# A change to a kernel

A Trainium2 kernel in Tile. Each change is traced through the code before it is run; then its result is given, and at the end why.

## The inputs

From the reference program:

~~~python
D_MODEL = 1024
BATCH = 1
SEQ = 256
DEPTH = 2
CTX_LEN = 256
GRID_W = 64
D_MIX = D_MODEL
RW_WIDTH = D_MIX // 2
RW_HEAD = 64
RW_HEADS = RW_WIDTH // RW_HEAD
RW_DECAY_RANK = 64
RW_A_RANK = 64
RW_V_RANK = 32
RW_G_RANK = 128
RW_GN_EPS = 64e-5
GLA_WIDTH = D_MIX - RW_WIDTH
GLA_HEADS = 4
GLA_DV = GLA_WIDTH // GLA_HEADS
GLA_DK = GLA_DV // 2
GLA_KW = GLA_HEADS * GLA_DK
GLA_GATE_RANK = 16
GLA_GATE_NORM = 16.0
GLA_CHUNK = 64
GLA_CONV = 3
GLA_NORM_EPS = 1e-5
D_FF = 2816
N_EXPERTS = 8
TOP_K = 2
N_DENSE = (DEPTH + 1) // 2
N_MOE = DEPTH // 2
NORM_EPS = 1e-6
RW_COLS = 3 * RW_WIDTH + 2 * RW_DECAY_RANK + 2 * RW_A_RANK + RW_G_RANK
GLA_QKV = 2 * GLA_KW + GLA_WIDTH
GLA_COLS = GLA_QKV + GLA_WIDTH + 2 * GLA_GATE_RANK
N_IN = RW_COLS + GLA_COLS
RW_SPLITS = [RW_WIDTH, 2 * RW_WIDTH, 3 * RW_WIDTH, 3 * RW_WIDTH + 2 * RW_DECAY_RANK, 3 * RW_WIDTH + 2 * RW_DECAY_RANK + 2 * RW_A_RANK]
kernel_name = 'hymba_rwkv7_gla_moe_prefix_dit'
~~~

The reference program's inputs, by name, type and shape:

~~~text
x: float32 [1, 256, 1024]
c: float32 [1, 1024]
ctx: float32 [1, 256, 1024]
c_ctx: float32 [1024]
ada_w: float32 [2, 1024, 6144]
ada_b: float32 [2, 6144]
norm_mix_pre: float32 [2, 1024]
norm_mix_post: float32 [2, 1024]
norm_ffn_pre: float32 [2, 1024]
norm_ffn_post: float32 [2, 1024]
w_in: float32 [2, 1024, 3488]
shift_mu: float32 [2, 1920]
rw_w_up: float32 [2, 2, 64, 512]
rw_w0: float32 [2, 2, 512]
rw_a_up: float32 [2, 2, 64, 512]
rw_a0: float32 [2, 2, 512]
rw_k_k: float32 [2, 512]
rw_k_a: float32 [2, 512]
rw_r_k: float32 [2, 8, 64]
rw_g_up: float32 [2, 128, 512]
rw_gn_w: float32 [2, 512]
rw_gn_b: float32 [2, 512]
rw_v_down: float32 [1, 512, 32]
rw_v_up: float32 [1, 32, 512]
rw_v0: float32 [1, 512]
gla_conv: float32 [2, 3, 1024]
gla_a_up: float32 [2, 2, 16, 256]
gla_a_b: float32 [2, 2, 256]
gla_gn_w: float32 [2, 512]
w_out: float32 [2, 1024, 1024]
ffn_w_gate: float32 [1, 1024, 2816]
ffn_w_up: float32 [1, 1024, 2816]
ffn_w_down: float32 [1, 2816, 1024]
moe_router: float32 [1, 1024, 8]
moe_w_gate: float32 [1, 8, 1024, 2816]
moe_w_up: float32 [1, 8, 1024, 2816]
moe_w_down: float32 [1, 8, 2816, 1024]
~~~

## The kernel

This version passes the check below. Parts that the changes do not touch are left out, as marked.

~~~python
import math
from contextlib import ExitStack
import numpy as np
import concourse.bass as bass
from concourse import mybir
F32 = mybir.dt.float32
F32R = mybir.dt.float32r
U32 = mybir.dt.uint32
I32 = mybir.dt.int32
AF = mybir.ActivationFunctionType
ALU = mybir.AluOpType
PSUM = bass.MemoryType.PSUM
X = mybir.AxisListType.X
P = 128
D = 1024
KB = 8
T = 512
DFF = 2816
NE = 8
L2 = 2
C = 64
PIECE = 2048
HALF = 1024
FILL_GLA = 2
RW_ROUNDS, RW_MID, RW_FRONT = 16, (6, 16), (0, 13)
ORDER = ([("gl", b) for b in (12, 2, 0, 4, 5, 3, 1, 6, 7, 8, 9, 10, 11)] +
         [("rw", b) for b in (14, 12, 13, 8, 9, 10, 11, 4, 0, 5, 1, 6, 2, 7, 3)])
FGROUPS = [(0, 8), (8, 15), (15, 22)]
FFN_END = 24 + 24 + 14 + 4 + 22 + 24
SCRATCH = {"vfirst": (P, 4, T), "rx": (P, 8, 256), "nsc": (2, 64, 1024), "tsc": (2, 64, 1024)}
DECAY = -math.exp(-0.5)
VEC = {}
_o = 0
for _n, _w in [("ada_b", 48), ("norm_mix_pre", 8), ("norm_mix_post", 8), ("norm_ffn_pre", 8),
               ("norm_ffn_post", 8), ("shift_mu", 15), ("rw_a0", 8), ("rw_k_k", 4), ("rw_k_a", 4),
               ("rw_r_k", 4), ("rw_gn_w", 4), ("rw_gn_b", 4), ("rw_v0", 4), ("gla_conv", 24), ("gla_gn_w", 4)]:
    VEC[_n] = (_o, _w)
    _o += _w
NVEC = _o
MID = {}
_o = 0
for _n, _w in [("w_up", 1024), ("a_up", 1024), ("g_up", 512)]:
    MID[_n] = (_o, _w)
    _o += _w
NMID = _o
MID2 = {}
_o = 0
for _n, _w in [("gla_up", 512), ("v_down", 128), ("v_up", 512)]:
    MID2[_n] = (_o, _w)
    _o += _w
NMID2 = _o
CST = {}
_o = 0
for _n, _w in [("ident", 128), ("ident2", 64), ("bones", 128), ("rmask", 256), ("tri65", 260), ("tri", 128),
               ("gmask", 256), ("stri", 128), ("iota", 128), ("smask", 6), ("sel", 2), ("eidx", 8), ("eye16", 256)]:
    CST[_n] = (_o, _w)
    _o += _w
NCST = _o
def constants():
    c = np.zeros((P, NCST), np.float32)
    def put(name, a):
        o, w = CST[name]
        c[:, o:o + w] = np.asarray(a, np.float32).reshape(P, w)
# ... lines 64 to 69 left out
    before = [s[:, None] < t[None], s[:, None] > t[None]]
# ... lines 71 to 73 left out
    half = np.stack([q < C, q >= C], 1)[:, :, None]
# ... lines 75 to 77 left out
    same = q[:, None] // C == q[None] // C
# ... lines 79 to 88 left out
def body(tc, nc, A, dbg=None):
    es = ExitStack()
    te, ve, sc, gp, sy = nc.tensor, nc.vector, nc.scalar, nc.gpsimd, nc.sync
    mm = te.matmul
    NR = 3
    cp = es.enter_context(tc.tile_pool(name="cp", bufs=1))
    wp = es.enter_context(tc.tile_pool(name="wp", bufs=2))
    pp = es.enter_context(tc.tile_pool(name="pp", bufs=2, space=PSUM))
    cnt = [0]
    def mark(s):
        if dbg is not None:
            dbg.append((nc.next_id(), s))
    def nm(s):
        cnt[0] += 1
        return f"{s}{cnt[0]}"
    def ps(tag):
        return pp.tile([P, 512], F32, tag=tag, name=nm("ps_" + tag))
    def pool(name, side="left"):
        return tc.tile_pool(name=nm(name), bufs=1, side=side)
    cst = cp.tile([P, NCST], F32, name="cst")
    vec = cp.tile([P, L2 * NVEC], F32, name="vec")
    K16 = cp.tile([P, 4], U32, name="k16")
    cc = cp.tile([P, KB, 2], F32, name="cc")
# ... lines 112 to 115 left out
    def K(name, a=0, b=None):
        o, w = CST[name]
        return cst[:, o + a:o + (w if b is None else b)]
    def V(l, name, a=0, b=None):
        o, w = VEC[name]
        o += l * NVEC
        return vec[:, o + a:o + (w if b is None else b)]
    ident, ident2, bones = K("ident"), K("ident2"), K("bones")
    ones = cp.tile([P, P], F32, name="ones")
    ve.memset(ones, 1.0)
    eps = {}
    for e in (1e-6, 64e-5, 1e-5):
        eps[e] = cp.tile([P, 1], F32, name=nm("eps"))
        ve.memset(eps[e], e)
    def bc(ap, n):
        return bass.AP(tensor=ap.tensor, offset=ap.offset, ap=[*ap.ap, [0, n]])
    def bcm(ap, n):
        a = ap.ap
        return bass.AP(tensor=ap.tensor, offset=ap.offset, ap=[a[0], [0, n], *a[1:]])
    def run(g):
        for _ in g:
            pass
    def where(g):
        while g.gi_yieldfrom is not None:
            g = g.gi_yieldfrom
        return f"{g.gi_code.co_name}:{g.gi_frame.f_lineno}"
    def steps(g, n):
        for _ in range(n):
            if dbg is not None and g.gi_frame is not None:
                dbg.append((nc.next_id(), "~" + where(g)))
            if next(g, g) is g:
                return False
        return True
    def chained(*gens):
        for g in gens:
            yield from g
    def interleave(*gens, fill=None, rate=1):
        gens = list(gens)
        while gens:
            gens = [g for g in gens if steps(g, 1)]
            if fill is not None:
                steps(fill, rate)
    def weave(rounds, *lanes, fill=None, nfill=0):
        lanes = [[g, n, a, e, 0] for g, n, a, e in lanes if g is not None]
        if fill is not None:
            lanes.append([fill, nfill, 0, rounds, 0])
        for i in range(rounds):
            for x in lanes:
                g, n, a, e, done = x
                want = min(n, max(0, math.ceil(n * (i + 1 - a) / (e - a))))
                steps(g, want - done)
                x[4] = max(done, want)
        for x in lanes:
            if x[0] is not fill:
                run(x[0])
    pieces = []
    class Stream:
        def __init__(self):
            self.raw, self.done = [], []
            self.i = 0
            self.sp = None
            self.nhi = 2
            self.limit = 1 << 30
        def load(self, upto):
            while len(self.raw) < min(upto, len(pieces)):
                src, n, split = pieces[len(self.raw)]
                t = wp.tile([P, PIECE], F32, tag="raw", name=nm("raw"), bufs=NR)
                sy.dma_start(t[:, :n], src)
                self.raw.append(t)
        def split(self, upto):
            while len(self.done) < min(upto, 2 * len(pieces)):
# ... lines 187 to 193 left out
                hi = self.sp.tile([P, HALF], F32R, tag="hi", name=nm("hi"), bufs=self.nhi)
                lo = self.sp.tile([P, HALF], F32R, tag="lo", name=nm("lo"), bufs=self.nhi)
# ... lines 196 to 198 left out
        def ahead(self, k, n):
            upto = k + 1
            while upto < min(k + n, self.limit, 2 * len(pieces)) and pieces[k // 2][2] and pieces[upto // 2][2]:
                upto += 1
            self.split(upto)
            self.load(k // 2 + NR)
        def take(self):
            k = self.i
            self.i += 1
            self.split(k + 1)
            r = self.done[k]
            self.done[k] = None
            if k % 2:
                self.raw[k // 2] = None
            return r
        def half(self):
            self.ahead(self.i, 2)
            return self.take()
        def get(self):
            self.ahead(self.i, self.nhi)
            a = self.take()
            b = self.take()
            return (a[0], b[0]), (a[1], b[1])
# ... lines 222 to 243 left out
    W = Stream()
    def dense(out, hl, off, stride, xh, xl, nk, n0, n1):
        hs, ls = hl
        for k in range(nk):
            o = off + k * stride
            h, lo, o = hs[o // HALF], ls[o // HALF], o % HALF
            for j, (w, x) in enumerate(((h, xh), (h, xl), (lo, xh))):
                mm(out, w[:, o:o + P], x[:, k, n0:n1], start=(k == 0 and j == 0), stop=(k == nk - 1 and j == 2))
    def dense_steps(out, w, xh, xl, n0):
        hi, lo = w
        for k in range(KB):
            o = slice(k * P, k * P + P)
            for j, (a, x) in enumerate(((hi, xh), (hi, xl), (lo, xh))):
                mm(out, a[:, o], x[:, k, n0:T], start=(k == 0 and j == 0), stop=(k == KB - 1 and j == 2))
            if k % 2:
                yield
    mods = [cp.tile([P, 48, 2], F32, name=f"mods{l}") for l in range(L2)]
    gsc = [[cp.tile([P, KB, 2], F32, name=f"gsc{l}{i}") for i in range(4)] for l in range(L2)]
    silc = cp.tile([P, KB, 32], F32, name="silc")
    csg = cp.tile([P, KB, 2], F32, name="csg")
# ... lines 264 to 266 left out
    def ada(l, i0, i1, tag="acc"):
        for i in range(i0, i1):
            raw = W.get()[0][0]
            pt = ps(tag)
            for kk in range(2):
                for q in range(4):
                    k = 2 * q + kk
                    mm(pt[32 * q:32 * q + 32, :256], silc[:, k, :], raw[:, k * 256:k * 256 + 256],
                       start=(kk == 0), stop=(kk == 1), tile_position=(0, 32 * q))
            row = wp.tile([P, 256], F32, tag="arow", name=nm("arow"), bufs=2)
            sc.copy(row, pt[:, :256])
            yield
            pt2 = ps(tag)
            for b in range(2):
                mm(pt2[:, 2 * b:2 * b + 2], row[:, b * P:b * P + P], K("sel"), start=True, stop=True)
            ve.tensor_tensor(mods[l][:, 2 * i:2 * i + 2, :], pt2[:, 0:4].rearrange("p (a b) -> p a b", b=2),
                             bc(V(l, "ada_b", 2 * i, 2 * i + 2), 2), ALU.add)
            if i % 4 == 3:
                c = i // 4
                m = mods[l][:, 8 * c:8 * c + 8, :]
                if c in (1, 4):
                    n = V(l, "norm_mix_pre" if c == 1 else "norm_ffn_pre")
                    ve.scalar_tensor_tensor(gsc[l][0 if c == 1 else 2], m, 1.0, bc(n, 2), ALU.add, ALU.mult)
                if c in (2, 5):
                    n = V(l, "norm_mix_post" if c == 2 else "norm_ffn_post")
                    ve.tensor_tensor(gsc[l][1 if c == 2 else 3], m, bc(n, 2), ALU.mult)
            yield
    SEG = [(0, 256, 1), (256, 512, 0)]
    def rstd_of(src, n0, tp, tag="acc"):
        n = T - n0
        pt = ps(tag)
        for k in range(KB):
            sq = tp.tile([P, T], F32, tag="xn", name=nm("nsq"), bufs=2)
            sc.activation(sq[:, :n], src[:, k, n0:T], AF.Square)
            mm(pt[:, :n], ones, sq[:, :n], start=(k == 0), stop=(k == KB - 1))
        r = tp.tile([P, T], F32, tag="rstd", name=nm("rstd"), bufs=1)
        sc.activation(r[:, :n], pt[:, :n], AF.Ln, bias=eps[1e-6], scale=1.0 / D)
        sc.activation(r[:, :n], r[:, :n], AF.Exp, scale=-0.5)
        return r
    def norm_mod(l, which, res, n0, hh, hl, tp, keep=None):
# ... lines 307 to 310 left out
        for k in range(KB):
            xn = tp.tile([P, T], F32, tag="xn", name=nm("xn"), bufs=2)
            ve.tensor_tensor(xn[:, :n], res[:, k, n0:T], r[:, :n], ALU.mult)
            h = keep[:, k, :] if keep is not None else tp.tile([P, T], F32, tag="h", name=nm("h"), bufs=1)
# ... lines 315 to 321 left out
    def add_out(l, which, m, res, n0, tp, dst=None):
        dst = res if dst is None else dst
        n = T - n0
        r = rstd_of(m, n0, tp)
        g = gsc[l][2 * which + 1]
        for k in range(KB):
            t = tp.tile([P, T], F32, tag="xn", name=nm("xn"), bufs=2)
            ve.tensor_tensor(t[:, :n], m[:, k, n0:T], r[:, :n], ALU.mult)
            for (a, b, q) in SEG:
                if a >= n0:
                    ve.scalar_tensor_tensor(dst[:, k, a:b], t[:, a - n0:b - n0], g[:, k, q:q + 1], res[:, k, a:b],
                                            ALU.mult, ALU.add)
    def gla_pair(l, n0, hp, M2, gab, q_, gk, gv, gad, og, tp):
        tb0 = n0 // P
        lg = tp.tile([P, 1024], F32, tag="lg", name=nm("lg")).rearrange("p (b d c) -> p b d c", b=4, d=2)
        vt = tp.tile([P, 4, 2, P], F32, tag="vt", name=nm("vt"))
        gu = M2("gla_up")[0:32, :].rearrange("p (d h c) -> p d h c", d=2, h=2)[:, :, hp, :]
        ga = gab.rearrange("p (d h c) -> p d h c", d=2, h=2)[:, :, hp, :]
        for t2 in range(2):
            z = ps("pa")
# ... lines 342 to 344 left out
            zt = tp.tile([P, 2, 2, P], F32, tag="ta", name=nm("zt"), bufs=2)
            na = tp.tile([P, 2, 2, P], F32, tag="tb", name=nm("na"), bufs=1)
# ... lines 347 to 352 left out
            pt = ps("pa")
# ... lines 354 to 359 left out
        E = tp.tile([P, 1024], F32, tag="E", name=nm("gE")).rearrange("p (d b c s) -> p d b c s", d=2, b=4, c=2)
        Ei = tp.tile([P, 1024], F32, tag="Ei", name=nm("gEi")).rearrange("p (d b c s) -> p d b c s", d=2, b=4, c=2)
        for par in range(2):
            rows = slice(par * C, par * C + C)
            lp_ = ps("pa")
# ... lines 365 to 372 left out
        qd = tp.tile([P, 2, T], F32, tag="qd", name=nm("qd"))
        ki = tp.tile([P, 2, T], F32, tag="ki", name=nm("ki"))
        pl = tp.tile([P, 2, 8], F32, tag="pl", name=nm("pl"))
# ... lines 376 to 381 left out
        ke = tp.tile([P, 1024], F32, tag="lg", name=nm("ke")).rearrange("p (d t) -> p d t", d=2)
# ... lines 383 to 386 left out
        att = tp.tile([P, 1024], F32, tag="E", name=nm("att")).rearrange("p (e b t) -> p e b t", e=2, b=4)
        nb = 4 - tb0
        for e in range(2):
            rows = slice(e * C, e * C + C)
            for d in range(2):
                pt = ps("pa")
# ... lines 393 to 401 left out
                else:
                    t = tp.tile([P, 4, P], F32, tag="ta", name=nm("am"), bufs=2)
# ... lines 404 to 406 left out
        S = [tp.tile([P, 1024], F32, tag=("Ei", "S")[d], name=nm("S")).rearrange("p (c t) -> p c t", c=8) for d in range(2)]
        order = [list(range(8)), [3, 2, 1, 0, 7, 6, 5, 4]]
        for n in range(0, 8, 2):
            pt = ps("pa")
# ... lines 411 to 413 left out
            kt = tp.tile([P, 2, P], F32, tag="kt", name=nm("kt"), bufs=2)
# ... lines 415 to 433 left out
        for e in range(2):
# ... lines 435 to 446 left out
            sq = tp.tile([P, T], F32, tag="ta", name=nm("sq"), bufs=2)
            rs = tp.tile([P, T], F32, tag="tb", name=nm("rs"), bufs=1)
            sc.activation(sq[:, :w], pt[:, :w], AF.Square)
            yield
            pn = ps("pa")
# ... lines 452 to 458 left out
    NB = 16
    nsc, tsc = A["nsc"], A["tsc"]
    def image(t, b, q):
        return bass.AP(tensor=t.tensor, offset=t.offset + (b % 2) * C * 1024 + q * NB * (1024 + 1),
                       ap=[[C, 16], [1024, NB], [1, NB]])
    def rwkv_front(l, b, X, tp):
        p, seg = b // 2, b % 2
        need_y = l == 0 or seg == 1
        M, w0b, a0h, fs, wag, v = X["M"], X["w0b"], X["a0h"], X["fs"], X["wag"], X["v"]
        r, k2 = X["r"][:, p, :], X["k2"][:, p, :, :]
        s0 = seg * 256
        tok = slice(s0, s0 + 256)
        def c4(ap):
            return ap.rearrange("p (c s) -> p c s", s=C)
        z = ps("pa")
        for i in range(2):
            mm(z[:, i * 256:i * 256 + 256], wag[:, 0, s0 + i * P:s0 + i * P + P], M("w_up", p * 256, p * 256 + 256),
               start=True, stop=True)
        sg = tp.tile([P, 2, 256], F32, tag="sg", name=nm("sg"))
        ve.tensor_tensor(sg, z.rearrange("p (b c) -> p b c", b=2), bcm(w0b[:, p * 256:p * 256 + 256], 2), ALU.add)
        sc.activation(sg, sg, AF.Tanh, scale=0.5)
        yield
        az = ps("pa")
        for d in range(2):
            mm(az[:, d * 256:d * 256 + 256], M("a_up", p * 256 + d * P, p * 256 + d * P + P), wag[:, 1, tok],
               start=True, stop=True)
        th = tp.tile([P, 2, 256], F32, tag="th", name=nm("th"))
        ve.tensor_scalar(sg, sg, 1.0, None, ALU.add)
        for d in range(2):
            sc.activation(th[:, d, :], az[:, d * 256:d * 256 + 256], AF.Tanh, scale=0.5,
                          bias=a0h[:, d * 4 + p:d * 4 + p + 1])
        yield
        E = tp.tile([P, 2, 4, 65], F32, tag="E", name=nm("E"))
        Ei = tp.tile([P, 2, 4, C], F32, tag="Ei", name=nm("Ei"))
        F = tp.tile([P, 2, 2, 256], F32, tag="F", name=nm("F"))
        for d in range(2):
            lt = ps("pa")
# ... lines 496 to 498 left out
            j = 4 * d + p
            ve.tensor_scalar(F[:, d], th, fs[:, j:j + 1], fs[:, 8 + j:9 + j], ALU.mult, ALU.add)
            l4 = lt[:, 0:260].rearrange("p (c s) -> p c s", s=65)
            sc.activation(E[:, d], l4, AF.Exp)
            sc.activation(Ei[:, d], l4[:, :, 1:65] if d == 0 else l4[:, :, 0:64], AF.Exp, scale=-1.0)
            yield
        arl = tp.tile([P, 2, 4, 2, C], F32, tag="arl", name=nm("arl"), bufs=3)
        bk = tp.tile([P, 2, 4, 2, C], F32, tag="bk", name=nm("bk"))
        def both(t):
            return bcm(c4(t), 2)
        def shifted(o0, o1):
            return bass.AP(tensor=E.tensor, offset=E.offset + o0, ap=[E.ap[0], [260 + o1 - o0, 2], [65, 4], [1, C]])
        for e in range(2):
            h = slice(e * C, e * C + C)
            gp.tensor_tensor(arl[h, :, :, 0, :], both(k2[:, e, tok])[h], shifted(0, 1)[h], ALU.mult)
        for i in range(2):
            ve.tensor_tensor(F[:, i], F[:, i], bcm(k2[:, i, tok], 2), ALU.mult)
            yield
            ve.tensor_tensor(bk[:, :, :, i, :], F[:, i].rearrange("p d (c s) -> p d c s", s=C), Ei, ALU.mult)
            yield
        if need_y:
            ve.tensor_tensor(arl[:, :, :, 1, :], both(r[:, tok]), shifted(1, 0), ALU.mult)
            yield
        Pt = tp.tile([P, 2, 4], F32, tag="Pt", name=nm("Pt"), bufs=3)
        for d in range(2):
            sc.copy(Pt[:, d, :], E[:, d, :, 64 if d == 0 else 0])
        AX = tp.tile([P, 2, 4, 2, C], F32, tag="AX", name=nm("AX"), bufs=3)
        AY = tp.tile([P, 2, 4, 2, C], F32, tag="AY", name=nm("AY"), bufs=3)
        n = 2 if need_y else 1
        for d in range(2):
            xp, yp = ps("pa"), ps("pa")
            for c in range(4):
                o = slice(c * P, c * P + n * C)
                for h, q in ((slice(0, C), xp), (slice(C, P), yp)):
                    mm(q[:, o], bk[h, d, c].rearrange("p a b -> p (a b)"),
# ... lines 534 to 539 left out
        Nt = tp.tile([P, 4, C], F32, tag="Nt", name=nm("Nt"))
# ... lines 541 to 546 left out
        XT = tp.tile([P, 2, 4, C], F32, tag="XT", name=nm("XT"), bufs=3)
        YT = tp.tile([P, 2, 4, C], F32, tag="YT", name=nm("YT"), bufs=3)
        for d in range(2):
            pt = ps("pa")
# ... lines 551 to 556 left out
        Nl = tp.tile([64, NB, NB], F32, tag="Nl", name=nm("Nl"))
        Tl = tp.tile([64, NB, NB], F32, tag="Tl", name=nm("Tl"))
        tmp = tp.tile([64, NB, NB], F32, tag="Tt", name=nm("Tt"))
# ... lines 560 to 568 left out
        if need_y:
            bt = tp.tile([P, 256], F32, tag="bt", name=nm("bt"))
# ... lines 571 to 575 left out
            if p not in X["bo"]:
                X["bo"][p] = tp.tile([P, T], F32, tag="bo", name=nm("bo"), bufs=2)
            pb = ps("pa")
            mm(pb[:, 0:256], bones, bt, start=True, stop=True)
            ve.tensor_tensor(X["bo"][p][:, tok], pb[:, 0:256], v[:, p, tok], ALU.mult)
        yield
    def rwkv_mid(l, b, X, tp):
        p, seg = b // 2, b % 2
        AX, AY, XT, YT, arl, Pt = X["front"].pop(b)
        v = X["v"]
        s0 = seg * 256
        Q = tp.tile([P, 2, 4, C], F32, tag="Q", name=nm("Q"), bufs=2)
        R = tp.tile([P, 2, 4, C], F32, tag="R", name=nm("R"), bufs=2)
# ... lines 589 to 595 left out
        ux = tp.tile([P, 2, 4, C], F32, tag="ux", name=nm("ux"), bufs=2)
        uy = tp.tile([P, 2, 4, C], F32, tag="uy", name=nm("uy"), bufs=2)
# ... lines 598 to 606 left out
        def prod(le, lo, re, ro):
            a, b = ps("pb"), ps("pb")
            for d in range(2):
                for c in range(4):
                    o = slice((d * 4 + c) * C, (d * 4 + c) * C + C)
                    mm(a[0:C, o], le(d, c), re(d, c), start=True, stop=True)
                    mm(b[C:P, o], lo(d, c), ro(d, c), start=True, stop=True)
            return [t[h].rearrange("p (d c s) -> p d c s", d=2, s=C) for t, h in ((a, slice(0, C)), (b, slice(C, P)))]
        def halves(t, u=None):
            u = t if u is None else u
            return (lambda d, c: (t, u)[d][0:C, d, c, :]), (lambda d, c: (t, u)[d][C:P, d, c, :])
        def cut(x, d):
            return x.rearrange("p c (q m s) -> p c q m s", q=2, m=2)[:, :, :, d, :]
# ... lines 620 to 622 left out
        Ym = tp.tile([P, 2, 4, C], F32, tag="Ym", name=nm("Ym"))
# ... lines 624 to 637 left out
        Ym = tp.tile([P, 2, 4, C], F32, tag="Ym", name=nm("Ym"))
# ... lines 639 to 646 left out
        for d in range(2):
            W = (R, Q)[d]
# ... lines 649 to 654 left out
    def rwkv_chain(l, b, X, tp):
        p, seg = b // 2, b % 2
        AX, AY, XT, YT, ux, uy, Wm, arl, Pt = X["mid"].pop(b)
        need_y = l == 0 or seg == 1
        if seg == 0:
            Sh = tp.tile([P, 2, 4, C], F32, tag="Sh", name=nm("Sh"), bufs=2)
            gp.memset(ux[0:C, :, 0:4:3, :], 0.0)
            gp.memset(uy[C:P, :, 0:4:3, :], 0.0)
        else:
            Sh = X["S"][p]
        def at(t, i, h=slice(0, P), s=None):
            b = t[h]
            st = t.ap[1][0]
            cs = t.ap[2][0]
            return bass.AP(tensor=b.tensor, offset=b.offset + i * cs, ap=[b.ap[0], [st + (3 - 2 * i) * cs, 2], *(
                [[1, C]] if s is None else s)])
        for i in range(4):
# ... lines 672 to 681 left out
            Rs = tp.tile([P, 2, C], F32, tag="Rs", name=nm("Rs"), bufs=2)
# ... lines 683 to 692 left out
            if seg == 0 or i < 3:
# ... lines 694 to 701 left out
                else:
                    X["S"][p] = tp.tile([P, 2, 4, C], F32, tag="Sh", name=nm("Sh"), bufs=2)
# ... lines 704 to 707 left out
                else:
                    t = tp.tile([P, 2, C], F32, tag="tS", name=nm("tS"), bufs=2)
# ... lines 710 to 726 left out
        s0 = seg * 256
        y = X["y"][:, p, s0:s0 + 256]
        sc.copy(y[0:C], a[0:C, 0:256])
        sc.copy(y[C:P], b[C:P, 0:256])
        if seg == 1:
            X["post"].append(p)
    def rwkv_post(l, p, X, tp):
        M, wag = X["M"], X["wag"]
        bo = X["bo"][p]
        n0 = 0 if l == 0 else 256
        n = T - n0
        y = X["y"][:, p, n0:]
        pm = ps("acc")
        mm(pm[:, :n], bones, y, start=True, stop=True)
        dv = tp.tile([P, T], F32, tag="dv", name=nm("dv"))
        sq = tp.tile([P, T], F32, tag="sq", name=nm("sq"))
        ve.scalar_tensor_tensor(dv[:, :n], pm[:, :n], -1.0 / C, y, ALU.mult, ALU.add)
        sc.activation(sq[:, :n], dv[:, :n], AF.Square)
        yield
        pv_ = ps("acc")
        mm(pv_[:, :n], bones, sq[:, :n], start=True, stop=True)
        sc.activation(sq[:, :n], pv_[:, :n], AF.Ln, scale=1.0 / C, bias=eps[64e-5])
        sc.activation(sq[:, :n], sq[:, :n], AF.Exp, scale=-0.5)
        ve.tensor_tensor(dv[:, :n], dv[:, :n], sq[:, :n], ALU.mult)
        yield
        ve.tensor_scalar(dv[:, :n], dv[:, :n], V(l, "rw_gn_w", p, p + 1), V(l, "rw_gn_b", p, p + 1), ALU.mult, ALU.add)
        ve.tensor_tensor(dv[:, :n], dv[:, :n], bo[:, n0:], ALU.add)
        pg = ps("acc")
        mm(pg[:, :n], M("g_up", p * P, p * P + P), wag[:, 2, n0:], start=True, stop=True)
        ve.scalar_tensor_tensor(y, pg[:, :n], 0.5, dv[:, :n], ALU.mult, ALU.mult)
        yield
    def mixing(l, hctx):
        n0 = 0 if l == 0 else 256
# ... lines 760 to 762 left out
        pv = lp.tile([P, 15 * 7 + 32], F32, name=f"pv{l}")
        og = lp.tile([P, 4, T], F32, name=f"og{l}")
        wag = lp.tile([P, 3, T], F32, name=f"wag{l}")
        v = lp.tile([P, 4, T], F32, name=f"v{l}")
        k2 = lp.tile([P, 4, 2, T], F32, name=f"k{l}")
        r = lp.tile([P, 4, T], F32, name=f"r{l}")
# ... lines 769 to 772 left out
        a0h, kah, kac, fs = pv[:, 105:113], pv[:, 113:117], pv[:, 117:121], pv[:, 121:137]
# ... lines 774 to 783 left out
        mid2 = glt.tile([P, NMID2], F32, name=f"mid2{l}")
        gab = glt.tile([P, 512], F32, name=f"gab{l}")
        q_ = glt.tile([P, 2, T], F32, name=f"q{l}")
        gk = glt.tile([P, 2, T], F32, name=f"gk{l}")
        gv = glt.tile([P, 4, T], F32, name=f"gv{l}")
        gad = glt.tile([32, T], F32, name=f"gad{l}")
        gp.dma_start(mid2, A["mid2"][l])
        gp.dma_start(gab, bass.AP(tensor=A["gab"].tensor, offset=l * 512, ap=[[0, P], [1, 512]]))
        def M2(name, a=0, b=None):
            o, w = MID2[name]
            return mid2[:, o + a:o + (w if b is None else b)]
        def shift_mix(pt, b, dst, s0):
            sc.activation(dst[:, s0:], pt[:, s0:], AF.Copy, scale=pv[:, 90 + b:91 + b])
            def acc(o, i, j):
                ve.scalar_tensor_tensor(o, i, pv[:, 15 * j + b:15 * j + b + 1], o, ALU.mult, ALU.add)
# ... lines 799 to 807 left out
        def conv_silu(pt, b, dst, s0):
            w = [V(l, "gla_conv", 8 * j + b, 8 * j + b + 1) for j in range(3)]
            t = hp.tile([P, T], F32, tag="xn", name=nm("cv"), bufs=2)
            sc.activation(t[:, s0:], pt[:, s0:], AF.Copy, scale=w[1])
            t2 = t[:, s0:].rearrange("p (a b) -> p a b", b=256)
            p2 = pt[:, s0:].rearrange("p (a b) -> p a b", b=256)
            ve.scalar_tensor_tensor(t2[:, :, 1:], p2[:, :, :-1], w[0], t2[:, :, 1:], ALU.mult, ALU.add)
            ve.scalar_tensor_tensor(t2[:, :, :-1], p2[:, :, 1:], w[2], t2[:, :, :-1], ALU.mult, ALU.add)
            th = hp.tile([P, T], F32, tag="h", name=nm("th"), bufs=1)
            sc.activation(th[:, s0:], t[:, s0:], AF.Tanh, scale=0.5)
            ve.scalar_tensor_tensor(dst[:, s0:], th[:, s0:], 1.0, t[:, s0:], ALU.add, ALU.mult)
# ... lines 819 to 837 left out
        def residual():
            vt = hp.tile([P, T], F32, tag="h", name="vt", bufs=1)
            pt = ps("pa")
# ... lines 841 to 845 left out
            for i in range(4):
                vf = hp.tile([P, T], F32, tag="xn", name=nm("vf"), bufs=2)
                sy.dma_start(vf, vfirst[:, i, :])
                pt = ps("pa")
                mm(pt, M2("v_up", P * i, P * i + P), vt, start=True, stop=True)
                t = hp.tile([P, T], F32, tag="rstd", name=nm("vs"), bufs=1)
# ... lines 852 to 856 left out
        if l == 1:
            pv0 = hp.tile([P, 4], F32, name="pv0")
# ... lines 859 to 863 left out
        fill = project(ORDER[13:])
# ... lines 865 to 871 left out
        else:
            run(residual())
        gls.close()
        hclose()
        mark(f"rwkv{l}")
        rp = left.enter_context(pool("rp"))
        mid = rp.tile([P, NMID], F32, name=f"mid{l}")
        w0b = rp.tile([P, 1024], F32, name=f"w0b{l}")
        gp.dma_start(mid, A["mid"][l])
        gp.dma_start(w0b, bass.AP(tensor=A["w0"].tensor, offset=l * 1024, ap=[[0, P], [1, 1024]]))
        y = rp.tile([P, 4, T], F32, name=f"y{l}")
        def M(name, a=0, b=None):
            o, w = MID[name]
            return mid[:, o + a:o + (w if b is None else b)]
        def kk_norm():
            for i in range(4):
                s = tp.tile([P, T], F32, tag="dv", name=nm("ks"))
                t = tp.tile([P, T], F32, tag="sq", name=nm("kt"))
                ve.tensor_scalar(s, k2[:, i, 1, :], V(l, "rw_k_k", i, i + 1), None, ALU.mult)
                sc.activation(t, s, AF.Square)
                pt = ps("pa")
                mm(pt, bones, t, start=True, stop=True)
                ve.tensor_scalar(t, pt, 1e-24, None, ALU.max)
                sc.activation(t, t, AF.Ln)
                sc.activation(t, t, AF.Exp, scale=-0.5)
                ve.tensor_tensor(k2[0:C, i, 0, :], s[0:C], t[0:C], ALU.mult)
                sc.copy(k2[C:P, i, 0, :], k2[C:P, i, 1, :])
                ve.tensor_tensor(k2[C:P, i, 1, :], s[C:P], t[C:P], ALU.mult)
                yield
        with pool("rw", "right") as tp:
            S = dict(M=M, w0b=w0b, a0h=a0h, fs=fs, wag=wag, r=r, k2=k2, v=v, y=y,
                     front={}, lanes={}, mid={}, S={}, bo={}, post=[])
            if l == 0:
                z = tp.tile([P, 512], F32, tag="Ym", name="zero")
                gp.memset(z, 0.0)
                for i in range(2):
                    for e in range(2):
                        sy.dma_start(tsc[i, :, e * 512:e * 512 + 512], z[e * C:e * C + C, :])
            run(kk_norm())
            sc.activation(wag[:, 0, :], wag[:, 0, :], AF.Tanh)
            sc.activation(wag[:, 2, n0:], wag[:, 2, n0:], AF.Tanh, scale=0.5)
            ve.tensor_scalar(wag[:, 2, n0:], wag[:, 2, n0:], 1.0, None, ALU.add)
            fill = chained(ada(0, 8, 24), ada(1, 0, 24)) if l == 0 else None
            run(rwkv_front(l, 0, S, tp))
            interleave(rwkv_front(l, 1, S, tp), fill=fill, rate=1)
            run(rwkv_mid(l, 0, S, tp))
            post = None
            for b in range(8):
                front = rwkv_front(l, b + 2, S, tp) if b < 6 else None
                half = rwkv_mid(l, b + 1, S, tp) if b < 7 else None
                chain = rwkv_chain(l, b, S, tp)
                weave(RW_ROUNDS, (chain, 16, 0, RW_ROUNDS), (half, 8, RW_MID[0], RW_MID[1]),
                      (front, 17, RW_FRONT[0], RW_FRONT[1]), (post, 3, 0, RW_ROUNDS), fill=fill, nfill=11)
                post = rwkv_post(l, S["post"].pop(), S, tp) if S["post"] else None
            run(post)
            if fill is not None:
                run(fill)
        return y, og, left
    vfirst = A["vfirst"]
    def out_proj(l, y, og, res, n0, tp):
        mark(f"out{l}")
        n = T - n0
        oh = tp.tile([P, KB, n], F32R, name=nm("oh"))
        ol = tp.tile([P, KB, n], F32R, name=nm("ol"))
        m = tp.tile([P, KB, T], F32, name=nm("m"))
# ... lines 937 to 948 left out
    def ffn(l, res, dst):
        mark("ffn")
        with pool("fh", "right") as hp:
            hh = hp.tile([P, KB, T], F32R, name="fhh")
            hl = hp.tile([P, KB, T], F32R, name="fhl")
            m = hp.tile([P, KB, T], F32, name="fm")
            norm_mod(l, 1, res, 0, hh, hl, hp)
            for g, (a, b) in enumerate(FGROUPS):
                ah, al = [], []
                for i in range(a, b):
# ... lines 959 to 962 left out
                    s = hp.tile([P, T], F32, tag="xn", name=nm("s"), bufs=2)
                    sc.activation(s, pg, AF.Silu)
                    ve.tensor_tensor(s, s, pu, ALU.mult)
                    ah.append(hp.tile([P, T], F32R, tag="ah", name=nm("ah"), bufs=9))
                    al.append(hp.tile([P, T], F32R, tag="al", name=nm("al"), bufs=9))
# ... lines 968 to 982 left out
    def moe(l, res):
        mark("moe")
        n0 = 256
        ms = ExitStack()
        mp = ms.enter_context(pool("mp", "right"))
        acc = mp.tile([P, KB, T], F32, name="macc")
        G = mp.tile([P, 2, NE, P], F32R, name="G")
        GT = mp.tile([P, NE, 256], F32R, name="GT")
        wsl = mp.tile([P, NE], F32, name="wsl")
        th = mp.tile([P, 2, D], F32R, name="tokh")
        tl = mp.tile([P, 2, D], F32R, name="tokl")
        comb = mp.tile([P, 2, NE], F32, name="comb")
        pos = mp.tile([P, 2, NE], F32, name="pos")
        sel = mp.tile([P, 2, NE], F32, name="sel")
        cnti = mp.tile([P, NE + 1], I32, name="cnti")
        with pool("mh", "right") as hp:
            h = hp.tile([P, KB, 256], F32, name="mh")
            rt = hp.tile([P, KB, NE], F32, name="router")
            gp.dma_start(rt, A["router"])
            norm_mod(l, 1, res, n0, None, None, hp, keep=h)
            lg = hp.tile([P, 2, NE], F32, name="lg")
# ... lines 1004 to 1011 left out
                    pt = ps("pa")
# ... lines 1013 to 1019 left out
            for i in range(2):
                m_ = hp.tile([P, 2], F32, name=nm("m"))
                s_ = hp.tile([P, 2, NE], F32, name=nm("s"))
                f_ = hp.tile([P, 2], F32, name=nm("f"))
                o_ = hp.tile([P, 2, NE], F32, name=nm("o"))
# ... lines 1025 to 1031 left out
                if i == 0:
                    l2 = hp.tile([P, 2, NE], F32, name="lg2")
                    ve.scalar_tensor_tensor(l2, o_, -3.0e38, lg, ALU.mult, ALU.add)
                    lg = l2
            e2 = hp.tile([P, 2], F32, name="e2")
            w1 = hp.tile([P, 2], F32, name="w1")
            t_ = hp.tile([P, 2, NE], F32, name="t_")
# ... lines 1039 to 1054 left out
            cf = hp.tile([P, NE + 1], F32, name="cf")
# ... lines 1056 to 1058 left out
        def slots(e, base, gt, g, w, tp):
            gf = [tp.tile([P, P], F32, tag="gf", name=nm("gf"), bufs=4) for _ in range(2)]
            for tb in range(2):
                if base:
                    p_ = tp.tile([P, 1], F32, tag="p_", name=nm("p_"), bufs=2)
# ... lines 1064 to 1068 left out
            pt = ps("pa")
# ... lines 1070 to 1072 left out
            pw = ps("pa")
# ... lines 1074 to 1076 left out
        def gather(e, g, tp, n=2):
            out = []
            for x, nme in ((th, "gh"), (tl, "gl")):
                o = tp.tile([P, KB, P], F32R, tag=nme, name=nm(nme), bufs=n)
                for q in range(2):
                    pt = ps("pa")
# ... lines 1083 to 1092 left out
                pt = ps("pa")
# ... lines 1094 to 1104 left out
        def expert(e, gh, gl, w, gt, tp, get, first):
            pd = [ps("pc"), ps("pc")]
            for c in range(11):
# ... lines 1108 to 1116 left out
                s = tp.tile([P, 256], F32, tag="es", name=nm("es"), bufs=2)
# ... lines 1118 to 1122 left out
                a_h = tp.tile([P, 256], F32R, tag="eah", name=nm("eah"), bufs=2)
                a_l = tp.tile([P, 256], F32R, tag="eal", name=nm("eal"), bufs=2)
# ... lines 1125 to 1133 left out
            yh = tp.tile([P, D], F32R, tag="yh", name=nm("yh"), bufs=1)
            yl = tp.tile([P, D], F32R, tag="yl", name=nm("yl"), bufs=1)
# ... lines 1136 to 1150 left out
        with tc.If(over > P):
            with pool("mo", "right") as tp:
                for e in range(NE):
                    ce = nc.values_load(cnti[0:1, e:e + 1], min_val=0, max_val=256)
                    with tc.If(ce > P):
                        g2 = tp.tile([P, 2, P], F32R, tag="g2", name=nm("g2"))
                        gt2 = tp.tile([P, 256], F32R, tag="gt2", name=nm("gt2"))
                        w2 = tp.tile([P, 1], F32, tag="w2", name=nm("w2"))
# ... lines 1159 to 1161 left out
                        def get():
                            t = tp.tile([P, PIECE], F32, tag="oraw", name=nm("oraw"), bufs=1)
                            sy.dma_start(t, A["moe"][e, i_[0]])
                            i_[0] += 1
                            hs, ls = [], []
                            for a in range(0, PIECE, PIECE // 2):
                                b = a + PIECE // 2
                                hs.append(tp.tile([P, PIECE // 2], F32R, tag="ohi", name=nm("ohi"), bufs=2))
                                ls.append(tp.tile([P, PIECE // 2], F32R, tag="olo", name=nm("olo"), bufs=2))
                                sc.copy(hs[-1], t[:, a:b])
                                ve.tensor_tensor(ls[-1], t[:, a:b], hs[-1], ALU.subtract)
                            return hs, ls
# ... lines 1174 to 1177 left out
    with tc.manual_schedule():
        state = {}
        def h_first(l):
# ... lines 1181 to 1184 left out
            hh = hp.tile([P, KB, T], F32R, name="hh0")
            hl = hp.tile([P, KB, T], F32R, name="hl0")
            with pool("ra") as ra:
                res = ra.tile([P, KB, T], F32, name="res0")
# ... lines 1189 to 1191 left out
            def close():
                hs.close()
                sp.close()
# ... lines 1195 to 1198 left out
        res = rb.tile([P, KB, T], F32, name="res")
# ... lines 1200 to 1208 left out
        res1 = ls.enter_context(pool("ra")).tile([P, KB, T], F32, name="res1")
# ... lines 1210 to 1212 left out
        def h_second(l):
# ... lines 1214 to 1219 left out
            hh = hp.tile([P, KB, T], F32R, name="hh1")
            hl = hp.tile([P, KB, T], F32R, name="hl1")
# ... lines 1222 to 1225 left out
            def close():
                hs.close()
                sp.close()
# ... lines 1229 to 1232 left out
        res = rb.tile([P, KB, T], F32, name="res")
# ... lines 1234 to 1246 left out
def pack(i):
    a = {n: np.asarray(x) for n, x in i.items()}
    def feat(x):
        return np.swapaxes(x.reshape(*x.shape[:-1], -1, P), -1, -2)
    def blocks(w):
        k, m = w.shape[-2:]
        w = w.reshape(*w.shape[:-2], k // P, P, m // P, P)
        return np.swapaxes(w, -4, -2)
    c = np.ascontiguousarray
    o = {}
    xc = np.concatenate([a["ctx"][0], a["x"][0]], 0)
    o["xc"] = c(xc.T.reshape(KB, P, T).transpose(1, 0, 2))
    o["cc"] = c(np.stack([feat(a["c"][0]), feat(a["c_ctx"])], -1))
    src = dict(a, rw_r_k=a["rw_r_k"].reshape(L2, 512), rw_v0=np.concatenate([np.zeros_like(a["rw_v0"]), a["rw_v0"]], 0))
    vec = [feat(src[n].reshape(L2, -1)) for n in VEC]
    o["vec"] = c(np.concatenate(vec, -1).transpose(1, 0, 2).reshape(P, L2 * NVEC))
    mid = np.zeros((L2, P, NMID), np.float32)
    mid2 = np.zeros((L2, P, NMID2), np.float32)
    def put(dst, at, n, x):
        s, w = at[n]
        dst[:x.shape[0], s:s + w] = x.reshape(x.shape[0], w)
    for l in range(L2):
        for n in ("w_up", "a_up"):
            x = np.zeros((2, C, 4, 2, P), np.float32)
            for d in range(2):
                x[d, :, :, d, :] = a["rw_" + n][l, d].reshape(C, 4, P)
            put(mid[l], MID, n, x.reshape(P, 1024))
        put(mid[l], MID, "g_up", a["rw_g_up"][l])
        g = np.zeros((32, 512), np.float32)
        g[:16, :256], g[16:, 256:] = a["gla_a_up"][l]
        put(mid2[l], MID2, "gla_up", g)
    put(mid2[1], MID2, "v_down", a["rw_v_down"][0].reshape(4, P, 32).transpose(1, 0, 2).reshape(P, P))
    put(mid2[1], MID2, "v_up", np.concatenate([a["rw_v_up"][0]] * 4, 0))
    o["mid"], o["mid2"] = mid, mid2
    o["w0"] = c(a["rw_w0"].reshape(L2, 2, 4, P).transpose(0, 2, 1, 3).reshape(L2, 1024))
    o["gab"] = c(a["gla_a_b"].reshape(L2, 512))
    o["ada"] = c(a["ada_w"].reshape(L2, KB, P, 24, 256).transpose(0, 3, 2, 1, 4).reshape(L2, 24, P, PIECE))
    w = a["w_in"]
    w = np.concatenate([w, np.zeros((L2, D, 27 * P + P - w.shape[2]), np.float32)], -1)
    b = blocks(w)
    b = b[:, [n + (15 if k == "gl" else 0) for k, n in ORDER]]
# ... lines 1288 to 1307 left out
def kernel(**inputs):
# ... lines 1309 to 1313 left out
    aps = {n: nc.dram_tensor(n, x.shape, mybir.dt.from_np(x.dtype), kind="ExternalInput").ap() for n, x in arrays.items()}
    for n, s in SCRATCH.items():
        aps[n] = nc.dram_tensor(n, s, F32).ap()
    aps["out"] = nc.dram_tensor("out", (P, KB, 256), F32, kind="ExternalOutput").ap()
# ... lines 1318 to 1323 left out
~~~

## The check

Each version is built for the chip and then run in the instruction-level simulator with its race detector on. The run must end, and the outputs must be finite and agree with the reference within bounds. A version can fail by a data race, a semaphore race, a deadlock, NaN or inf, wrong values, a read of memory that it has not written, or a refusal by the build. The simulator fills memory that was never written with NaN and refuses most reads of bytes that still belong to an earlier tile. Tile gives a tile its slot at its first write; tiles of one tag take their slots in the order in which the code first writes them, while other ready work may be reordered; a deadlock over slots is found when the kernel is built.

## Change 1, to the kernel above

~~~diff
--- before.py
+++ after.py
@@ -22,7 +22,7 @@
 PIECE = 2048
 HALF = 1024
 FILL_GLA = 2
-RW_ROUNDS, RW_MID, RW_FRONT = 16, (6, 16), (0, 13)
+RW_ROUNDS, RW_PAIRS, RW_MID, RW_FRONT = 16, (0, 7), (4, 14), (6, 16)
 ORDER = ([("gl", b) for b in (12, 2, 0, 4, 5, 3, 1, 6, 7, 8, 9, 10, 11)] +
          [("rw", b) for b in (14, 12, 13, 8, 9, 10, 11, 4, 0, 5, 1, 6, 2, 7, 3)])
 FGROUPS = [(0, 8), (8, 15), (15, 22)]
@@ -37,12 +37,6 @@
     VEC[_n] = (_o, _w)
     _o += _w
 NVEC = _o
-MID = {}
-_o = 0
-for _n, _w in [("w_up", 1024), ("a_up", 1024), ("g_up", 512)]:
-    MID[_n] = (_o, _w)
-    _o += _w
-NMID = _o
 MID2 = {}
 _o = 0
 for _n, _w in [("gla_up", 512), ("v_down", 128), ("v_up", 512)]:
@@ -464,7 +458,14 @@
     def rwkv_front(l, b, X, tp):
         p, seg = b // 2, b % 2
         need_y = l == 0 or seg == 1
-        M, w0b, a0h, fs, wag, v = X["M"], X["w0b"], X["a0h"], X["fs"], X["wag"], X["v"]
+        if seg == 0:
+            X["up"][p] = tp.tile([P, 768], F32, tag="up", name=nm("up"), bufs=2)
+            sy.dma_start(X["up"][p][:, 0:512], A["up"][l, p])
+            w0 = A["w0"]
+            sy.dma_start(X["up"][p][:, 512:768], bass.AP(tensor=w0.tensor, offset=w0.offset + (l * 4 + p) * 256,
+                                                         ap=[[0, P], [1, 256]]))
+        up = X["up"][p]
+        a0h, fs, wag = X["a0h"], X["fs"], X["wag"]
         r, k2 = X["r"][:, p, :], X["k2"][:, p, :, :]
         s0 = seg * 256
         tok = slice(s0, s0 + 256)
@@ -472,15 +473,15 @@
             return ap.rearrange("p (c s) -> p c s", s=C)
         z = ps("pa")
         for i in range(2):
-            mm(z[:, i * 256:i * 256 + 256], wag[:, 0, s0 + i * P:s0 + i * P + P], M("w_up", p * 256, p * 256 + 256),
+            mm(z[:, i * 256:i * 256 + 256], wag[:, 0, s0 + i * P:s0 + i * P + P], up[:, 0:256],
                start=True, stop=True)
         sg = tp.tile([P, 2, 256], F32, tag="sg", name=nm("sg"))
-        ve.tensor_tensor(sg, z.rearrange("p (b c) -> p b c", b=2), bcm(w0b[:, p * 256:p * 256 + 256], 2), ALU.add)
+        ve.tensor_tensor(sg, z.rearrange("p (b c) -> p b c", b=2), bcm(up[:, 512:768], 2), ALU.add)
         sc.activation(sg, sg, AF.Tanh, scale=0.5)
         yield
         az = ps("pa")
         for d in range(2):
-            mm(az[:, d * 256:d * 256 + 256], M("a_up", p * 256 + d * P, p * 256 + d * P + P), wag[:, 1, tok],
+            mm(az[:, d * 256:d * 256 + 256], up[:, 256 + d * P:256 + d * P + P], wag[:, 1, tok],
                start=True, stop=True)
         th = tp.tile([P, 2, 256], F32, tag="th", name=nm("th"))
         ve.tensor_scalar(sg, sg, 1.0, None, ALU.add)
@@ -502,7 +503,7 @@
             sc.activation(E[:, d], l4, AF.Exp)
             sc.activation(Ei[:, d], l4[:, :, 1:65] if d == 0 else l4[:, :, 0:64], AF.Exp, scale=-1.0)
             yield
-        arl = tp.tile([P, 2, 4, 2, C], F32, tag="arl", name=nm("arl"), bufs=3)
+        arl = tp.tile([P, 2, 4, 2, C], F32, tag="arl", name=nm("arl"), bufs=4)
         bk = tp.tile([P, 2, 4, 2, C], F32, tag="bk", name=nm("bk"))
         def both(t):
             return bcm(c4(t), 2)
@@ -519,9 +520,18 @@
         if need_y:
             ve.tensor_tensor(arl[:, :, :, 1, :], both(r[:, tok]), shifted(1, 0), ALU.mult)
             yield
-        Pt = tp.tile([P, 2, 4], F32, tag="Pt", name=nm("Pt"), bufs=3)
+        Pt = tp.tile([P, 2, 4], F32, tag="Pt", name=nm("Pt"), bufs=4)
         for d in range(2):
             sc.copy(Pt[:, d, :], E[:, d, :, 64 if d == 0 else 0])
+        X["scaled"][b] = (arl, bk, F, Pt)
+        yield
+    def rwkv_pairs(l, b, X, tp):
+        p, seg = b // 2, b % 2
+        need_y = l == 0 or seg == 1
+        r, v = X["r"][:, p, :], X["v"]
+        s0 = seg * 256
+        tok = slice(s0, s0 + 256)
+        arl, bk, F, Pt = X["scaled"].pop(b)
         AX = tp.tile([P, 2, 4, 2, C], F32, tag="AX", name=nm("AX"), bufs=3)
         AY = tp.tile([P, 2, 4, 2, C], F32, tag="AY", name=nm("AY"), bufs=3)
         n = 2 if need_y else 1
@@ -731,7 +741,7 @@
         if seg == 1:
             X["post"].append(p)
     def rwkv_post(l, p, X, tp):
-        M, wag = X["M"], X["wag"]
+        gup, wag = X["gup"], X["wag"]
         bo = X["bo"][p]
         n0 = 0 if l == 0 else 256
         n = T - n0
@@ -752,7 +762,7 @@
         ve.tensor_scalar(dv[:, :n], dv[:, :n], V(l, "rw_gn_w", p, p + 1), V(l, "rw_gn_b", p, p + 1), ALU.mult, ALU.add)
         ve.tensor_tensor(dv[:, :n], dv[:, :n], bo[:, n0:], ALU.add)
         pg = ps("acc")
-        mm(pg[:, :n], M("g_up", p * P, p * P + P), wag[:, 2, n0:], start=True, stop=True)
+        mm(pg[:, :n], gup[:, p * P:p * P + P], wag[:, 2, n0:], start=True, stop=True)
         ve.scalar_tensor_tensor(y, pg[:, :n], 0.5, dv[:, :n], ALU.mult, ALU.mult)
         yield
     def mixing(l, hctx):
@@ -875,14 +885,9 @@
         hclose()
         mark(f"rwkv{l}")
         rp = left.enter_context(pool("rp"))
-        mid = rp.tile([P, NMID], F32, name=f"mid{l}")
-        w0b = rp.tile([P, 1024], F32, name=f"w0b{l}")
-        gp.dma_start(mid, A["mid"][l])
-        gp.dma_start(w0b, bass.AP(tensor=A["w0"].tensor, offset=l * 1024, ap=[[0, P], [1, 1024]]))
+        gup = rp.tile([P, 512], F32, name=f"gup{l}")
+        gp.dma_start(gup, A["gup"][l])
         y = rp.tile([P, 4, T], F32, name=f"y{l}")
-        def M(name, a=0, b=None):
-            o, w = MID[name]
-            return mid[:, o + a:o + (w if b is None else b)]
         def kk_norm():
             for i in range(4):
                 s = tp.tile([P, T], F32, tag="dv", name=nm("ks"))
@@ -899,8 +904,8 @@
                 ve.tensor_tensor(k2[C:P, i, 1, :], s[C:P], t[C:P], ALU.mult)
                 yield
         with pool("rw", "right") as tp:
-            S = dict(M=M, w0b=w0b, a0h=a0h, fs=fs, wag=wag, r=r, k2=k2, v=v, y=y,
-                     front={}, lanes={}, mid={}, S={}, bo={}, post=[])
+            S = dict(gup=gup, a0h=a0h, fs=fs, wag=wag, r=r, k2=k2, v=v, y=y,
+                     up={}, scaled={}, front={}, lanes={}, mid={}, S={}, bo={}, post=[])
             if l == 0:
                 z = tp.tile([P, 512], F32, tag="Ym", name="zero")
                 gp.memset(z, 0.0)
@@ -913,15 +918,16 @@
             ve.tensor_scalar(wag[:, 2, n0:], wag[:, 2, n0:], 1.0, None, ALU.add)
             fill = chained(ada(0, 8, 24), ada(1, 0, 24)) if l == 0 else None
             run(rwkv_front(l, 0, S, tp))
-            interleave(rwkv_front(l, 1, S, tp), fill=fill, rate=1)
-            run(rwkv_mid(l, 0, S, tp))
+            run(rwkv_pairs(l, 0, S, tp))
+            interleave(rwkv_front(l, 1, S, tp), fill=fill)
+            interleave(rwkv_mid(l, 0, S, tp), chained(rwkv_pairs(l, 1, S, tp), rwkv_front(l, 2, S, tp)), fill=fill)
             post = None
             for b in range(8):
-                front = rwkv_front(l, b + 2, S, tp) if b < 6 else None
-                half = rwkv_mid(l, b + 1, S, tp) if b < 7 else None
-                chain = rwkv_chain(l, b, S, tp)
-                weave(RW_ROUNDS, (chain, 16, 0, RW_ROUNDS), (half, 8, RW_MID[0], RW_MID[1]),
-                      (front, 17, RW_FRONT[0], RW_FRONT[1]), (post, 3, 0, RW_ROUNDS), fill=fill, nfill=11)
+                weave(RW_ROUNDS, (rwkv_chain(l, b, S, tp), 16, 0, RW_ROUNDS),
+                      (rwkv_pairs(l, b + 2, S, tp) if b < 6 else None, 7, *RW_PAIRS),
+                      (rwkv_mid(l, b + 1, S, tp) if b < 7 else None, 8, *RW_MID),
+                      (rwkv_front(l, b + 3, S, tp) if b < 5 else None, 10, *RW_FRONT),
+                      (post, 3, 0, 5), fill=fill, nfill=11)
                 post = rwkv_post(l, S["post"].pop(), S, tp) if S["post"] else None
             run(post)
             if fill is not None:
@@ -1260,24 +1266,22 @@
     src = dict(a, rw_r_k=a["rw_r_k"].reshape(L2, 512), rw_v0=np.concatenate([np.zeros_like(a["rw_v0"]), a["rw_v0"]], 0))
     vec = [feat(src[n].reshape(L2, -1)) for n in VEC]
     o["vec"] = c(np.concatenate(vec, -1).transpose(1, 0, 2).reshape(P, L2 * NVEC))
-    mid = np.zeros((L2, P, NMID), np.float32)
+    up = np.zeros((L2, 4, P, 2, 256), np.float32)
     mid2 = np.zeros((L2, P, NMID2), np.float32)
     def put(dst, at, n, x):
         s, w = at[n]
         dst[:x.shape[0], s:s + w] = x.reshape(x.shape[0], w)
     for l in range(L2):
-        for n in ("w_up", "a_up"):
-            x = np.zeros((2, C, 4, 2, P), np.float32)
+        for j, n in enumerate(("w_up", "a_up")):
             for d in range(2):
-                x[d, :, :, d, :] = a["rw_" + n][l, d].reshape(C, 4, P)
-            put(mid[l], MID, n, x.reshape(P, 1024))
-        put(mid[l], MID, "g_up", a["rw_g_up"][l])
+                up[l, :, d * C:d * C + C, j, d * P:d * P + P] = a["rw_" + n][l, d].reshape(C, 4, P).transpose(1, 0, 2)
         g = np.zeros((32, 512), np.float32)
         g[:16, :256], g[16:, 256:] = a["gla_a_up"][l]
         put(mid2[l], MID2, "gla_up", g)
     put(mid2[1], MID2, "v_down", a["rw_v_down"][0].reshape(4, P, 32).transpose(1, 0, 2).reshape(P, P))
     put(mid2[1], MID2, "v_up", np.concatenate([a["rw_v_up"][0]] * 4, 0))
-    o["mid"], o["mid2"] = mid, mid2
+    o["up"], o["mid2"] = up.reshape(L2, 4, P, 512), mid2
+    o["gup"] = c(a["rw_g_up"])
     o["w0"] = c(a["rw_w0"].reshape(L2, 2, 4, P).transpose(0, 2, 1, 3).reshape(L2, 1024))
     o["gab"] = c(a["gla_a_b"].reshape(L2, 512))
     o["ada"] = c(a["ada_w"].reshape(L2, KB, P, 24, 256).transpose(0, 3, 2, 1, 4).reshape(L2, 24, P, PIECE))
~~~

### Trace

1. Hunks in order.
   - Constants: `RW_PAIRS` (0, 7), `RW_MID` (4, 14), `RW_FRONT` (6, 16).
   - `MID`/`NMID` removed.
   - `rwkv_front`: tile `up`, [P, 768], tag "up", bufs 2, two DMAs on `sy`. `M`, `w0b` and `v` dropped.
   - `z`, `sg` and `az` read slices of `up`.
   - `arl` and `Pt` go from bufs 3 to 4. Front ends by storing `(arl, bk, F, Pt)` in `X["scaled"][b]`; the rest becomes `rwkv_pairs`.
   - `rwkv_post`: `gup` replaces `M("g_up")`.
   - `mixing`: `mid` and `w0b` tiles go, `gup` [P, 512] comes. `S` gains `up` and `scaled`.
   - Driver: prologue and weave rebuilt, and `post` now spans rounds 0 to 5.
   - `pack`: `up` and `gup` replace `mid`.

2. Does the new packing keep the values? The old `x[d, :, :, d, :]` with shape (2, C, 4, 2, P) put head pair p, direction d at partitions d*64.. and columns p*256 + d*128... The new assignment `up[l, :, d * C:d * C + C, j, d * P:d * P + P]` uses integers and slices only, so its shape is (4, 64, 128), matching `reshape(C, 4, P).transpose(1, 0, 2)`. After the reshape to (L2, 4, P, 512), `w_up` is columns 0..255 and `a_up` 256..511. The reads `up[:, 0:256]` and `up[:, 256 + d * P:...]` are the old blocks, and the off-diagonal quarters stay zero from `np.zeros`.

3. `w0` source: the old row began at l*1024, cut at p*256. The new offset `(l * 4 + p) * 256` equals l*1024 + p*256. Last trip l=1, p=3: 1792 to 2047 of 2048, in bounds. The destination is columns 512..767, so 768 columns are all written. `gup`: `rw_g_up` per layer is 128 x 512, as `put` required; `gup[:, p * P:p * P + P]` is the old slice. SBUF fp32 operands keep their quadrant and partition starts.

4. Is `up` written before it is read? Front runs in order b = 0..7; seg 0 (even b) allocates and seg 1 reuses `X["up"][p]`. Front(0) loads p=0, front(2) p=1 into the other slot, front(4) p=2 into the first. Slot 0's last reader is front(1), issued earlier, so the slot does free. Both DMAs are tracked by Tile; the matmuls wait.

5. Does every consumer find its dictionary entry?
   - Prologue: front 0, pairs 0, front 1, then mid 0 beside the chain of pairs 1, front 2.
   - Weave b=0: chain 0, pairs 2 (scaled by front 2), mid 1 (front entry from pairs 1), front 3.
   - Weave b=4: chain 4, pairs 6, mid 5, front 7.
   - Weave b=5: pairs 7, mid 6, no front. Weave b=7: chain 7 only.
   Each producer ends one weave earlier, because `run(x[0])` drains all lanes but the fill.

6. Slot counts for tiles crossing stages. In weave b, `arl` is live for chain b, mid b+1, pairs b+2 and front b+3: four, and bufs is 4. `Pt` likewise. `AX`, `AY`, `XT`, `YT` are born in pairs b+2 and live for mid b+1 and chain b: three, as bufs 3 gives.

7. `F` and `bk` keep one slot (pool bufs 1) yet now outlive front. Does front(b+3) write them before pairs(b+2) has issued its last read? Lane order within a round is chain, pairs, mid, front, post.
   - Pairs wants ceil(7*(i+1)/7) = i+1 steps: 1 at round 0, 4 at round 3, 7 at round 6.
   - Front wants ceil(10*(i-5)/10): 0 to round 5, 1 at round 6, 3 at round 8, 10 at round 15.
   - Front step 1 does `sg`; step 3 first writes `F` (after two yields); `bk` is written at step 6.
   So `F` is first rewritten at round 8, after seven pairs steps. Were pairs to hold an eighth yield before the bonus, the tail would come from the drain after round 15, and the `F` write would wait on a read queued behind it.

8. How many yields has pairs? Front's printed ones are 2, then 2 in the d loop, 4 in the i loop, 1 under `need_y`, and the new 1: ten, exactly the budget 10. Pairs has one final yield printed; those in the AX loop, the Nt block, the XT loop and the `need_y` block are left out. One per d in two loops, one after Nt, one under `need_y` and the last would be 7, matching the budget, but that is not printed. The old lane's 17 leaves 8 after the first nine, so the count stays open. No printed line shows an overrun.

9. The prologue puts `F` in strict order: pairs 0 completes before front 1, and `chained` finishes pairs 1 before front 2. No overlap there.

10. `bo`, bufs 2: in weave b = 2p+2, pairs(2p+4) may allocate bo(p+2), needing bo(p) free, which `rwkv_post` reads in its third step. Post with (0, 5) wants 1 at round 0, 2 at rounds 1 and 2, ceil(12/5) = 3 at round 3. The bonus sits in the tail of pairs, near round 6. Post's read is issued first. For l=1 the bonus belongs to odd blocks, a weave later still.

11. `ux`, `uy`, `Q`, `R` with bufs 2: mid(b+1) starts at round 4 instead of 6 and takes the slot of b-1, whose chain was drained in the previous weave. Starting earlier changes nothing.

12. DRAM images use `b % 2`. Pairs b+2 writes parity b while mid b+1 reads the other parity; mid b ended a weave earlier. In the prologue, mid 0 and pairs 1 differ in parity.

13. PSUM: the new seam puts pairs and front on tag "pa" together only in round 6, each printed front segment consuming its bank before its yield. Post stays on "acc" with the ada fill, which evacuates `pt` in the segment that fills it.

14. Names in `rwkv_pairs`: `p`, `need_y`, `r`, `v`, `tok`, `arl`, `bk`, `F`, `Pt` are all bound. `c4`, `both` and `E` are no longer in scope; the printed lines of pairs do not use them, and the left-out ones are not guessed at.

15. Space per partition: removed 10240 + 4096 = 14336 bytes; added 2048 (`gup`), 6144 (`up`), 4096 (`arl`), 32 (`Pt`) = 12320. The total shrinks.

16. Weighing: packing, offsets, slots and stage order agree. The riskiest new access is front(b+3) rewriting the single `F` slot held in `X["scaled"]`; `RW_PAIRS` (0, 7) ahead of `RW_FRONT` (6, 16) closes it as far as the budget of 7 covers pairs. A deadlock over that slot is the only residual, resting on unprinted yields. The forecast is a pass.

Verdict before the run: it passes the check (chance of passing: 73 in 100).

### Result

The version passed the check.

## Why change 1 passed

A near version deadlocked:

~~~text
DeadlockException: Deadlock detected!
Tile bo675_3739 (needed by I-3742, InstTensorTensor from kernel.py::590) is waiting for a slot of tag 'bo' of pool 'rw287' (bufs=2); all of that tag's slots are held by bo328_2043, bo488_2791.
Tile ps_pa686_3796 (needed by I-3797, InstMatmult from kernel.py::484) is waiting for a slot of tag 'pa' of pool 'pp' (bufs=2); all of that tag's slots are held by ps_pa676_3740, ps_pa680_3764.
Tile raw709_3897 (needed by I-3898, InstDMACopy from kernel.py::177) is waiting for a slot of tag 'raw' of pool 'wp' (bufs=3); all of that tag's slots are held by raw643_3576, raw662_3656, raw688_3803.
[cut]
~~~

From that version to this one:

~~~diff
--- before.py
+++ after.py
@@ -928,5 +928,5 @@
                       (rwkv_mid(l, b + 1, S, tp) if b < 7 else None, 8, *RW_MID),
                       (rwkv_front(l, b + 3, S, tp) if b < 5 else None, 10, *RW_FRONT),
-                      (post, 3, 0, RW_ROUNDS), fill=fill, nfill=11)
+                      (post, 3, 0, 5), fill=fill, nfill=11)
                 post = rwkv_post(l, S["post"].pop(), S, tp) if S["post"] else None
             run(post)
~~~

The tight place is the tag `bo`, `bufs=2`. `rwkv_post` reads `bo[:, n0:]` in its third step; `rwkv_pairs` allocates a new `bo` at its end. On layer 0, weave b=2 runs post of p=0 beside pairs 4, which needs a third tile while p=0 and p=1 hold both slots.

`(post, 3, 0, 5)` keeps it right: want is ceil(3(i+1)/5), so the third step is issued in round 3. Pairs wants i+1 of 7 steps, so its seventh falls in round 6. The bonus stands just before the final printed `yield`, after left-out lines.

The near version had `(post, 3, 0, RW_ROUNDS)`: ceil(3(i+1)/16) reaches 3 only in round 10, after the bonus. Its message says `bo675_3739` waits on `bo328_2043` and `bo488_2791`, likely p=2 waiting on p=0 and p=1. The read that would free p=0 then stands later in the code than the write that needs its slot. The `pa` and `raw` waits are likely downstream; the list is cut.

The original kernel had the same post span, but its bonus came later: the nine printed yields before the split and seven in pairs would put it in front's sixteenth step, round 11 by `RW_FRONT` (0, 13), after post's round 10. With two slots, moving the bonus ahead of round 10 required moving post's read earlier too. The deciding rule: a slot frees only after its tile's last access, and under `tc.manual_schedule()` each engine issues its instructions in the order written, so the read cannot go ahead of the write that waits for the slot.

On a chip. No chip run of this version is shown, and a pass in the simulator leaves that open.

The trace in hindsight. The forecast was right. Step 10 decided it: its counts, third post step in round 3 and bonus near round 6, recompute correctly, and the near version's deadlock is exactly the reverse order.

Step 16 is false in "A deadlock over that slot is the only residual", meaning `F`: the `bo` slot is a second one, since its order also depends on where the bonus sits among pairs' yields, and it is the one that deadlocked in the near version.

The other counts hold: step 7's rounds, step 8's ten front yields, step 15's 14336 against 12320 bytes. Steps 8, 12 and 14 rest on left-out lines: pairs' yields, the image accesses, and the names used there. The pass settles that the slots of `F` and `bo` cause no deadlock, which is found when the kernel is built; it does not print the yield count.

To carry over. When a generator is split and its tail is moved to earlier rounds, recompute the round of the last read of every small-`bufs` tile it reallocates, here post's `bo` read, and check that it is issued before the new allocation.
